# A change to a kernel

A Trainium2 kernel in raw Bass. Each change is traced through the code before it is run; then its result is given, and at the end why.

## The inputs

From the reference program:

~~~python
D_MODEL = 1024
BATCH = 1
SEQ = 256
DEPTH = 2
GRID_W = 64
CTX_LEN = 256
D_INNER = 2 * D_MODEL
SSD_WIDTH = D_INNER // 2
SSD_HEAD_DIM = 64
SSD_HEADS = SSD_WIDTH // SSD_HEAD_DIM
SSD_GROUPS = 2
SSD_STATE = 128
SSD_TAPS = 5
SSD_CHUNK = 128
CONF_WIDTH = D_INNER // 4
CONF_TAPS = 31
SC_WIDTH = D_INNER // 4
SC_TAPS = 3
D_FF = 2816
N_MOD = 9
MACARON_WEIGHT = 0.5
EPS = 1e-6
GN = SSD_GROUPS * SSD_STATE
XBC_WIDTH = SSD_WIDTH + 2 * GN
SSD_IN = XBC_WIDTH + 2 * SSD_HEADS
IN_WIDTH = SSD_IN + SSD_WIDTH + 2 * CONF_WIDTH + 3 * SC_WIDTH
kernel_name = "hybrid_ssd_conformer_shortconv_dit_block"
_drawn_inputs = setup_inputs
def setup_inputs(seed: int = 0) -> dict:
    key = jax.random.key(seed)
    ks = iter(jax.random.split(key, 32))
    nrm = lambda shape, s: jax.random.normal(next(ks), shape, jnp.float32) * s
    L = DEPTH
    dt0 = jnp.exp(jax.random.uniform(next(ks), (L, 2, SSD_HEADS), jnp.float32, np.log(1e-3), np.log(1e-1)))
    return {
        'x': nrm((BATCH, SEQ, D_MODEL), 1.0),
        'c': nrm((BATCH, D_MODEL), 1.0),
        'ctx': nrm((BATCH, CTX_LEN, D_MODEL), 1.0),
        'c_ctx': nrm((D_MODEL,), 1.0),
        'w_mod': nrm((L, D_MODEL, N_MOD * D_MODEL), D_MODEL ** -0.5),
        'b_mod': nrm((L, N_MOD * D_MODEL), 0.02),
        'norm_pre': 1.0 + nrm((L, 3, D_MODEL), 0.05),
        'norm_post': 1.0 + nrm((L, 3, D_MODEL), 0.05),
        'ffn_w_gate': nrm((L, 2, D_MODEL, D_FF), D_MODEL ** -0.5),
        'ffn_w_up': nrm((L, 2, D_MODEL, D_FF), D_MODEL ** -0.5),
        'ffn_w_down': nrm((L, 2, D_FF, D_MODEL), D_FF ** -0.5),
        'w_in': nrm((L, D_MODEL, IN_WIDTH), D_MODEL ** -0.5),
        'ssd_conv_w': nrm((L, SSD_TAPS, XBC_WIDTH), SSD_TAPS ** -0.5),
        'ssd_conv_b': nrm((L, XBC_WIDTH), 0.02),
        'ssd_dt_bias': dt0 + jnp.log(-jnp.expm1(-dt0)),
        'ssd_a_log': jnp.log(jax.random.uniform(next(ks), (L, 2, SSD_HEADS), jnp.float32, 1.0, 16.0)),
        'ssd_d': 1.0 + nrm((L, SSD_HEADS), 0.1),
        'ssd_norm': 1.0 + nrm((L, SSD_WIDTH), 0.05),
        'conf_conv_w': nrm((L, CONF_TAPS, CONF_WIDTH), CONF_TAPS ** -0.5),
        'conf_conv_b': nrm((L, CONF_WIDTH), 0.02),
        'conf_ln_g': 1.0 + nrm((L, CONF_WIDTH), 0.05),
        'conf_ln_b': nrm((L, CONF_WIDTH), 0.02),
        'sc_conv_w': nrm((L, SC_TAPS, SC_WIDTH), SC_TAPS ** -0.5),
        'sc_conv_b': nrm((L, SC_WIDTH), 0.02),
        'w_out': nrm((L, D_INNER, D_MODEL), D_INNER ** -0.5),
    }
def setup_inputs(seed=0):
    import zlib
    import numpy as np
    out = dict(_drawn_inputs(seed))
    spreads = {}
    factors = {'ssd_conv_b': 7.398,
     'ssd_d': 6.263,
     'ssd_norm': 3.129,
     'conf_conv_b': 8.0,
     'conf_ln_g': 5.852,
     'conf_ln_b': 35.163,
     'sc_conv_b': 7.854,
     'ctx': 4.19}
    for name, (base, spread) in spreads.items():
        noise = np.random.default_rng([zlib.crc32(name.encode()), seed]).standard_normal(out[name].shape)
        drawn = base * np.exp(spread * noise) if base else spread * noise
        out[name] = jnp.asarray(drawn.astype(out[name].dtype))
    for name, factor in factors.items():
        out[name] = (out[name] * factor).astype(out[name].dtype)
    return out
~~~

## The kernel

This version passes the check below. Parts that the changes do not touch are left out, as marked.

~~~python
from contextlib import ExitStack
import concourse.bass as bass
from concourse import mybir
F32 = mybir.dt.float32
F32R = mybir.dt.float32r
ALU = mybir.AluOpType
ACT = mybir.ActivationFunctionType
P = 128
CTX = 256
TOK = 512
TT = TOK // P
GRID = 64
EPS = 1e-6
FULL = (0, TOK)
LATENT = (CTX, TOK - CTX)
class Signal:
    def __init__(self, sem):
        self.sem, self.base, self.count = sem, 0, 0
# ... lines 19 to 21 left out
    def at(self, k):
        return k + self.base if not isinstance(k, int) or k > 0 else self.base
# ... lines 24 to 38 left out
def load_panel(K, sp, slot, src, kn):
    sp.dma_start(K.raw[:, slot, 0:kn, :], src).then_inc(K.raw_full[slot].inc(16), 16)
def weight_hi(K, act, panel_k, slot, half, kn, nth):
    act.wait_ge(K.raw_full[slot].sem, K.raw_full[slot].landed(panel_k))
    act.wait_ge(K.half_done.sem, K.half_done.at(nth - 1))
    ins = K.nc.scalar.activation(K.wh[:, half, 0:kn, :], K.raw[:, slot, 0:kn, half * P:half * P + P],
                                 ACT.Copy)
    ins.then_inc(K.hi_done.inc(), 1)
def weight_lo(K, dve, slot, half, kn, nth):
    dve.wait_ge(K.hi_done.sem, K.hi_done.at(nth + 1))
    ins = K.nc.vector.tensor_tensor(K.wl[:, half, 0:kn, :], K.raw[:, slot, 0:kn, half * P:half * P + P],
                                    r32(K.wh[:, half, 0:kn, :]), ALU.subtract)
    ins.then_inc(K.lo_done.inc(), 1)
def split_ahead_act(K, act):
    act.wait_ge(K.raw_full[0].sem, K.raw_full[0].own())
    act.wait_ge(K.half_done.sem, K.half_done.own())
    for half in range(2):
        ins = K.nc.scalar.activation(K.wh[:, half, :, :], K.raw[:, 0, :, half * P:half * P + P], ACT.Copy)
        ins.then_inc(K.hi_done.inc(), 1)
def split_ahead_dve(K, dve):
    for half in range(2):
        dve.wait_ge(K.hi_done.sem, K.hi_done.own(1 - half))
        ins = K.nc.vector.tensor_tensor(K.wl[:, half, :, :], K.raw[:, 0, :, half * P:half * P + P],
                                        r32(K.wh[:, half, :, :]), ALU.subtract)
        ins.then_inc(K.lo_done.inc(), 1)
def product_half(K, pe, bank, half, kn, xh, xl, tok, first, last, nth, ready=None, after_k=None):
    t0, tn = tok
    pe.wait_ge(K.lo_done.sem, K.lo_done.at(nth + 1))
    for k in range(kn):
        if ready:
            pe.wait_ge(ready[0].sem, ready[0].at(ready[1] + k + 1))
        h, l = xh(k)[:, t0:t0 + tn], xl(k)[:, t0:t0 + tn]
        K.nc.tensor.matmul(bank[:, 0:tn], K.wh[:, half, k, :], h, start=first and k == 0, stop=False)
        K.nc.tensor.matmul(bank[:, 0:tn], K.wh[:, half, k, :], l, start=False, stop=False)
        ins = K.nc.tensor.matmul(bank[:, 0:tn], K.wl[:, half, k, :], h, start=False, stop=last and k == kn - 1)
        if after_k and k < kn - 1:
            after_k(k)
    ins.then_inc(K.half_done.inc(), 1)
# ... lines 77 to 82 stand in the diff
            if not 0 <= k < 8:
                continue
            pe.wait_ge(K.ul_ready.sem, K.ul_ready.at(k + 1))
            h, l, bank = uh[:, k, t0:t0 + tn], ul[:, k, t0:t0 + tn], banks[half]
            K.nc.tensor.matmul(bank[:, 0:tn], K.wh[:, half, k, :], h, start=k == 0, stop=False)
            K.nc.tensor.matmul(bank[:, 0:tn], K.wh[:, half, k, :], l, start=False, stop=False)
            ins = K.nc.tensor.matmul(bank[:, 0:tn], K.wl[:, half, k, :], h, start=False, stop=k == 7)
            if k == 7:
                ins.then_inc(K.half_done.inc(), 1)
def load_mod(K, sp, w_mod, q, panel):
    sp.wait_ge(K.mod_lo.sem, K.mod_lo.at(2 * panel))
    sp.dma_start(K.raw_mod[:, :, :], panel_src(w_mod, 0, 8, P * q)).then_inc(K.mod_full.inc(16), 16)
def mod_hi(K, act, h, parity, panel):
    act.wait_ge(K.mod_full.sem, K.mod_full.landed(panel + 1))
    act.wait_ge(K.mod_mm.sem, K.mod_mm.at(h))
    ins = K.nc.scalar.activation(K.mod_split[:, 0], K.raw_mod[:, :, parity * P:parity * P + P], ACT.Copy)
    ins.then_inc(K.mod_hi_done.inc(), 1)
def mod_lo(K, dve, h, parity):
    dve.wait_ge(K.mod_hi_done.sem, K.mod_hi_done.at(h + 1))
    ins = K.nc.vector.tensor_tensor(K.mod_split[:, 1], K.raw_mod[:, :, parity * P:parity * P + P],
                                    r32(K.mod_split[:, 0]), ALU.subtract)
    ins.then_inc(K.mod_lo.inc(), 1)
COND_AT = P - 4
def mod_mm(K, pe, h, split, group, group_h):
    pe.wait_ge(K.mod_lo.sem, K.mod_lo.at(h + 1))
    if h == group_h and group:
        pe.wait_ge(K.mod_row.sem, K.mod_row.at(group))
    row, parity = 4 * ((h - group_h) // 2), h % 2
    for k in range(8):
        cond = K.cond[:, COND_AT + P * k - row:COND_AT + P * k - row + P]
        out = K.bank[4][:, parity * 2 * P:(parity + 1) * 2 * P].rearrange("p (w n) -> p w n", w=2)
        ins = K.nc.tensor.matmul(out, cond, split[:, :, k, :], start=h == group_h and k == 0, stop=True, skip_group_check=True)
# ... lines 115 to 123 left out
def mod_turn_pe(K, pe, group):
    pe.wait_ge(K.mod_row.sem, K.mod_row.at(group + 1))
    pe.wait_ge(K.mod_evac.sem, K.mod_evac.at(2 * group))
    for t in range(2):
        ins = K.nc.tensor.transpose(K.bank[7][:, t * P:t * P + P], K.rows[:, t * P:t * P + P], K.ident[:, :])
    ins.then_inc(K.mod_fold.inc(), 1)
def mod_out_dve(K, dve, layer, q, panels, group):
# ... lines 131 to 133 left out
    bias = K.par[:, layer, 0, q:q + 2 * panels].rearrange("p (j t) -> p t j", t=2)
# ... lines 135 to 141 left out
def sums_pe(K, pe, src, tok, first, last):
    for t in range(tok[1] // P):
        ins = K.nc.tensor.matmul(K.bank[5][:, t:t + 1], src[:, t * P:t * P + P], K.ones[:, 0:1],
                                 start=first and t == 0, stop=last, skip_group_check=True)
    ins.then_inc(K.stat_done.inc(), 1)
def pair_sums_dve(K, dve, squares, tok, i, nth):
    a, b = squares[:, 2 * i, 0:tok[1]], squares[:, 2 * i + 1, 0:tok[1]]
    dve.wait_ge(K.square_ready.sem, K.square_ready.at(8 * nth + 2 * i + 2))
    K.nc.vector.tensor_tensor(a, a, b, ALU.add).then_inc(K.pair_ready.inc(), 1)
def pair_sums_pe(K, pe, squares, tok, nth):
    for i in range(4):
        pe.wait_ge(K.pair_ready.sem, K.pair_ready.at(4 * nth + i + 1))
        sums_pe(K, pe, squares[:, 2 * i, :], tok, i == 0, i == 3)
def rstd_act(K, act, tok, width, stats, nth):
    n = tok[1] // P
    act.wait_ge(K.stat_done.sem, K.stat_done.at(stats))
    ins = K.nc.scalar.activation(K.ms[:, 0:n], K.bank[5][:, 0:n], ACT.Sqrt, scale=1.0 / width, bias=K.eps[:, 0:1])
    ins.then_inc(K.ms_ready.inc(), 1)
def rstd_dve(K, dve, tok, nth):
    n = tok[1] // P
    dve.wait_ge(K.ms_ready.sem, K.ms_ready.at(nth))
    if nth > 1:
        dve.wait_ge(K.rb_ready.sem, K.rb_ready.at(nth - 1))
    K.nc.vector.reciprocal(K.rstd[:, 0:n], K.ms[:, 0:n]).then_inc(K.rstd_ready.inc(), 1)
def rstd_pe(K, pe, tok, nth):
    pe.wait_ge(K.rstd_ready.sem, K.rstd_ready.at(nth))
    for t in range(tok[1] // P):
        ins = K.nc.tensor.matmul(K.bank[6][:, t * P:t * P + P], K.rstd[:, t:t + 1].to_broadcast([P, P]), K.ident[:, :],
                                 start=True, stop=True)
    ins.then_inc(K.rb_ready.inc(), 1)
def next_rms_act(K, act, tok, squares, nth):
    t0, tn = tok
    act.wait_ge(K.turn.sem, K.turn.at(1 + PACKS + 8))
    for j in range(8):
        act.wait_ge(K.res_ready.sem, K.res_ready.at(j + 1))
        ins = K.nc.scalar.activation(squares[:, j, 0:tn], K.res[:, j, t0:t0 + tn], ACT.Square)
        ins.then_inc(K.square_ready.inc(), 1)
    rstd_act(K, act, tok, 1024, 4, nth)
def next_rms_pe(K, pe, tok, squares, nth):
    pair_sums_pe(K, pe, squares, tok, 0)
    rstd_pe(K, pe, tok, nth)
def next_rms_dve(K, dve, tok, squares, nth):
    for i in range(4):
        pair_sums_dve(K, dve, squares, tok, i, 0)
    rstd_dve(K, dve, tok, nth)
# ... lines 187 to 199 left out
def pre_gain_dve(K, dve, layer, which):
# ... lines 201 to 205 left out
    g = K.par[:, layer, 0, 72 + 8 * which:80 + 8 * which].unsqueeze(2).to_broadcast([P, 8, 2])
    nc.vector.tensor_tensor(K.gain[:, :, :], K.gain[:, :, :], g, ALU.mult).then_inc(K.dve_step.inc(), 1)
def prenorm_dve(K, dve, layer, which, tok, un_buf, uh, ul):
    t0, tn = tok
    nc = K.nc
    def normed(j):
        dve.wait_ge(K.ul_ready.sem, K.ul_ready.own())
        ins = nc.vector.tensor_tensor(un_buf[:, j % 2, 0:tn], K.res[:, j, t0:t0 + tn], K.bank[6][:, 0:tn], ALU.mult)
# ... lines 214 to 216 left out
        if j < 7:
            normed(j + 1)
        dve.wait_ge(K.uh_ready.sem, K.uh_ready.at(j + 1))
        ins = nc.vector.tensor_tensor(ul[:, j, t0:t0 + tn], un_buf[:, j % 2, 0:tn], r32(uh[:, j, t0:t0 + tn]), ALU.subtract)
        ins.then_inc(K.ul_ready.inc(), 1)
def post_gain_dve(K, dve, layer, which, weight):
    nc = K.nc
    gate = K.mod[:, layer, 8 * (3 * which + 2):8 * (3 * which + 3), :]
    dve.wait_ge(K.mod_evac.sem, K.mod_evac.own())
    nc.vector.tensor_scalar(K.pgain[:, :, :], gate, weight, None, ALU.mult).then_inc(K.dve_step.inc(), 1)
    dve.wait_ge(K.dve_step.sem, K.dve_step.own())
    g = K.par[:, layer, 0, 96 + 8 * which:104 + 8 * which].unsqueeze(2).to_broadcast([P, 8, 2])
    nc.vector.tensor_tensor(K.pgain[:, :, :], K.pgain[:, :, :], g, ALU.mult).then_inc(K.pgain_ready.inc(), 1)
def post_tile_act(K, act, bank, j, tok, y):
    t0, tn = tok
    if j >= 2:
        act.wait_ge(K.sq_added.sem, K.sq_added.at(j - 1))
    K.nc.scalar.activation(K.sq[:, min(j, 1), 0:tn], bank[:, 0:tn], ACT.Square).then_inc(K.sq_ready.inc(), 1)
    for s in range(2):
        if s * CTX >= t0:
            a = s * CTX - t0
            ins = K.nc.scalar.activation(y[:, j, a:a + CTX], bank[:, a:a + CTX], ACT.Copy, scale=K.pgain[:, j, s:s + 1])
    ins.then_inc(K.y_ready.inc(), 1)
def post_tile_dve(K, dve, j, tok):
    dve.wait_ge(K.sq_ready.sem, K.sq_ready.at(j + 1))
    if j >= 2:
        dve.wait_ge(K.sq_added.sem, K.sq_added.at(j - 1))
    total, more = K.sq[:, 0, 0:tok[1]], K.sq[:, 1, 0:tok[1]]
# ... lines 245 to 255 stand in the diff
    own = 0
    for j in range(8):
        if j in POOL_TILES:
            K.nc.vector.tensor_tensor(y[:, j, 0:tn], y[:, j, 0:tn], K.bank[6][:, 0:tn], ALU.mult).then_inc(K.yr_ready.inc(), 1)
            continue
        part = K.bank[own][:, 0:tn]
        own += 1
        K.nc.vector.tensor_tensor(part, y[:, j, 0:tn], K.bank[6][:, 0:tn], ALU.mult).then_inc(K.yb_ready.inc(), 1)
# ... lines 264 to 273 stand in the diff
        pool.wait_ge(K.yr_ready.sem, K.yr_ready.at(n + 1))
        ins = K.nc.gpsimd.tensor_tensor(K.res[:, j, t0:t0 + tn], K.res[:, j, t0:t0 + tn], y[:, j, 0:tn], ALU.add)
# ... lines 276 to 292 stand in the diff
        self.K, self.w, self.parts, self.xh, self.xl, self.tok, self.xtok, self.y = K, w, parts, xh, xl, tok, xtok, y
        self.order = order
        self.halves, self.panels, self.stats, self.norms = halves, panels, stats, norms
        self.mods, self.mod_h, self.mod_layer, self.mod_q = mods, mod_h, mod_layer, mod_q
        self.next_norm, self.norm_follows, self.gain = next_norm, bool(next_norm), gain
        self.mod_group = 1 if mod_h else 0
        self.kstart = [sum(parts[:n]) for n in range(len(parts))]
        self.n_panels = len(order)
        self.first = [p == min(q for q in range(len(order)) if order[q][0] == order[p][0]) for p in range(len(order))]
        self.last = [p == max(q for q in range(len(order)) if order[q][0] == order[p][0]) for p in range(len(order))]
    def src(self, p):
        pair, part = self.order[p]
        return panel_src(self.w, self.kstart[part], self.parts[part], 2 * P * pair), self.parts[part]
    def sp(self, sp, following):
        K = self.K
        for p in range(self.n_panels):
            if p < self.mods // 2:
                load_mod(K, sp, K.w_mod[self.mod_layer], self.mod_q + 2 * p, self.mod_h // 2 + p)
            if p + 2 < self.n_panels:
                src, kn = self.src(p + 2)
            elif p + 2 - self.n_panels < len(following):
                src, kn = following[p + 2 - self.n_panels]
            else:
                continue
            sp.wait_ge(K.lo_done.sem, K.lo_done.at(self.halves + 2 * p + 2))
            load_panel(K, sp, p % 2, src, kn)
    def pe(self, pe, bank_free, before, ready):
        K, n = self.K, 0
        for p, (pair, part) in enumerate(self.order):
            k0 = self.kstart[part]
            for half in range(2):
                j = 2 * pair + half
                if self.first[p] and pair >= 2:
                    pe.wait_ge(K.y_ready.sem, K.y_ready.at(j - 3))
                elif self.first[p]:
                    bank_free(pair)
                before(n)
                product_half(K, pe, K.bank[2 * (pair % 2) + half], half, self.parts[part], lambda k: self.xh(k0 + k),
                             lambda k: self.xl(k0 + k), self.xtok, self.first[p], self.last[p], self.halves + n,
                             ready.get(n))
                h = self.mod_h + n
                if n < self.mods:
                    mod_mm(K, pe, h, K.mod_split, self.mod_group, self.mod_h)
                if n == 0 and self.mod_group:
                    mod_turn_pe(K, pe, 0)
# ... lines 338 to 345 stand in the diff
    def act(self, act, skip=0):
        K = self.K
        for n in range(2 * self.n_panels + 2):
            p, half, h = n // 2, n % 2, self.mod_h + n
            if skip <= n < 2 * self.n_panels:
                weight_hi(K, act, self.panels + p // 2, p % 2, half, self.parts[self.order[p][1]], self.halves + n)
            if n == 2:
                act.wait_ge(K.pgain_ready.sem, K.pgain_ready.at(1))
            if 1 <= n <= self.mods:
                mod_hi(K, act, h - 1, 1 - half, (h - 1) // 2)
            if n >= 2 and self.last[p - 1]:
                j = 2 * self.order[p - 1][0] + half
                act.wait_ge(K.half_done.sem, K.half_done.at(self.halves + n - 1))
                post_tile_act(K, act, K.bank[2 * (j // 2 % 2) + j % 2], j, self.tok, self.y)
        rstd_act(K, act, self.tok, 1024, self.stats + 1, self.norms)
        if self.norm_follows:
            split_ahead_act(K, act)
            residual_rms_act(K, act, self.tok, self.y, self.stats + 1, self.norms + 1)
    def dve(self, dve, skip=0):
        K = self.K
        for n in range(2 * self.n_panels + 2):
            p, half, h = n // 2, n % 2, self.mod_h + n
            if skip <= n < 2 * self.n_panels:
                weight_lo(K, dve, p % 2, half, self.parts[self.order[p][1]], self.halves + n)
            if n >= 2 and self.last[p - 1] and self.order[p - 1][0] + half:
                post_tile_dve(K, dve, 2 * self.order[p - 1][0] + half, self.tok)
            if 1 <= n <= self.mods:
                mod_lo(K, dve, h - 1, 1 - half)
            if n == 0 and self.mod_group:
                mod_rows_dve(K, dve, self.mod_h - 1, 0)
            if n == 1:
                if self.mod_group:
                    mod_out_dve(K, dve, self.mod_layer, self.mod_q - self.mod_h, self.mod_h // 2, 0)
                self.gain(dve)
            if n == 2 and self.next_norm:
                pre_gain_dve(K, dve, *self.next_norm)
            if self.mods and n == self.mods + 1:
# ... lines 383 to 392 stand in the diff
    w_gate, w_up, w_down = K.w_gate[layer, ff], K.w_up[layer, ff], K.w_down[layer, ff]
    w_mod = K.w_mod[mod_layer] if mod_layer is not None else None
    t0, tn = tok
    FT = K.d_ff // P
    pairs = FT // 2
    with ExitStack() as mem:
        tag = f"{layer}{which}"
        if mods_loop or mods_down:
            K.raw_mod = mem.enter_context(nc.sbuf_tensor("raw_mod" + tag, [P, 8, 2 * P], F32))
            K.mod_split = mem.enter_context(nc.sbuf_tensor("mod_split" + tag, [P, 2, 8, P], F32R))
            K.rows = mem.enter_context(nc.sbuf_tensor("mod_rows" + tag, [P, 2 * P], F32))
        hh = mem.enter_context(nc.sbuf_tensor("hh" + tag, [P, FT, tn], F32R))
        with ExitStack() as under:
            hf = under.enter_context(nc.sbuf_tensor("hf" + tag, [P, FT, tn], F32))
        hl = mem.enter_context(nc.sbuf_tensor("hl" + tag, [P, FT, tn], F32R))
        with ExitStack() as up_mem:
            uh = up_mem.enter_context(nc.sbuf_tensor("uh" + tag, [P, 8, TOK], F32R))
            ul = up_mem.enter_context(nc.sbuf_tensor("ul" + tag, [P, 8, TOK], F32R))
            sil = up_mem.enter_context(nc.sbuf_tensor("sil" + tag, [P, 2, TOK], F32))
        y = mem.enter_context(nc.sbuf_tensor("y" + tag, [P, 8, TOK], F32))
        out = OutProduct(K, w_down, (8, 8, FT - 16), [(pair, part) for pair in range(4) for part in range(3)], lambda k: hh[:, k, :], lambda k: hl[:, k, :], tok, (0, tn), y,
                         4 * pairs, pairs, 0, 1, next_norm,
                         lambda dve: post_gain_dve(K, dve, layer, which, 0.5), mods_down, 4 * pairs if mods_loop else 0, mod_layer,
                         mod_q + (4 * pairs if mods_loop else 0))
        block = mem.enter_context(nc.Block(no_gpsimd_drain=True))
        @block.sync
        def _(sp):
            def next_panels(i, gate, up):
                sp.wait_ge(K.lo_done.sem, K.lo_done.at(4 * i + 2))
# ... lines 422 to 435 left out
        def _(pe):
# ... lines 437 to 450 left out
            def bank_free(pair):
                read = (K.silu_done, K.prod_done)[pair]
# ... lines 453 to 458 left out
        def _(pool):
            residual_pool(K, pool, tok, y)
        @block.scalar
        def _(act):
# ... lines 463 to 500 left out
        def _(dve):
# ... lines 502 to 551 left out
        steps, at = [], 0
# ... lines 553 to 570 left out
HALVES = [(kind, 2 * pair + half) for kind, pair in
# ... lines 572 to 587 left out
def reads(n, who):
    return sum(READER[kind] == who for kind, _ in HALVES[:n + 1])
# ... lines 590 to 597 left out
def mix_in(K, M, layer, last, following):
# ... lines 599 to 603 left out
    with ExitStack() as mem:
        def sb(name, shape, dt=F32):
            return mem.enter_context(nc.sbuf_tensor(f"{name}_{layer}", shape, dt))
        uh, ul = sb("mix_uh", [P, 8, TOK], F32R), sb("mix_ul", [P, 8, TOK], F32R)
        cpad = sb("conf_pad", [P, 2, TOK // GRID, GRID + 2 * CONF_HALO])
        conf = M.yc
        spc = sb("sc_pad_ctx", [P, 2, CTX + 2])
        spx = sb("sc_pad_x", [P, 2, TOK - CTX + 2 * GRID])
        gate = sb("gate", [P, 2, TOK])
        with ExitStack() as early:
            def sb_early(name, shape, dt=F32):
                return early.enter_context(nc.sbuf_tensor(f"{name}_{layer}", shape, dt))
            bpad = sb_early("xbc_pad", [P, 2, 2, CTX + 4])
            acc = sb_early("conv_acc", [P, 2, TOK])
# ... lines 618 to 620 left out
        spare = K.sq[:, :, :].rearrange("p b n -> p (b n)")
# ... lines 622 to 624 left out
        dtr = spare[0:32, 0:TOK]
# ... lines 626 to 642 left out
        par = K.par[:, layer]
# ... lines 644 to 647 left out
        def _(sp):
# ... lines 649 to 671 left out
        def _(pool):
# ... lines 673 to 687 left out
        def _(pe):
            def scan_steps():
# ... lines 690 to 692 left out
                for seq in plan.seqs:
                    for c in range(CHUNKS):
# ... lines 695 to 697 left out
                        for j in range(8):
                            ins = nc.tensor.transpose(K.bank[4 + j // 4][:, j % 4 * P:j % 4 * P + P], fm(j, t), K.ident[:, :])
# ... lines 700 to 703 left out
                        for g in range(2):
                            ins = nc.tensor.transpose(K.bank[7][:, g * P:g * P + P], fm(8 + g, t), K.ident[:, :])
# ... lines 706 to 723 left out
                    for c in range(CHUNKS):
# ... lines 725 to 731 left out
                        def y_turn(g):
                            pe.wait_ge(K.ytm_ready.sem, K.ytm_ready.at(gs + g + 1))
                            pe.wait_ge(K.g_ready.sem, K.g_ready.at(gs + g))
                            for i in range(4):
                                h = GH * g + 2 * i
                                ins = nc.tensor.transpose(K.bank[7][:, i * P:i * P + P],
                                                          ytm[:, h:h + 2, :].rearrange("p h n -> p (h n)"), K.ident[:, :])
# ... lines 739 to 771 left out
            for n, (kind, tile) in enumerate(HALVES):
# ... lines 773 to 776 left out
                if n == Z_AT:
                    for _ in scan:
# ... lines 779 to 792 left out
                if n == DT_AT:
                    pe.wait_ge(K.dt_rows.sem, K.dt_rows.at(1))
                    for t in range(TT):
                        ins = nc.tensor.transpose(K.bank[4][:, 32 * t:32 * t + 32], dtr[:, t * P:t * P + P], K.ident[0:32, 0:32])
                    ins.then_inc(K.dt_raw.inc(), 1)
                if n == DT_AT + 4:
                    pe.wait_ge(K.dt_ready.sem, K.dt_ready.at(1))
                    for d in range(2):
                        nc.tensor.matmul(K.bank[4][:, 64 * d:64 * d + 64], K.tri[:, d, :], a[:, :, d, :], start=True, stop=True)
# ... lines 802 to 804 left out
                if n == DT_AT + 6:
                    pe.wait_ge(K.cum_read.sem, K.cum_read.at(1))
                    ins = nc.tensor.transpose(K.bank[4][:, 2 * P:3 * P], cum[:, :, :, :].rearrange("p d t h -> p (d t h)"), K.ident[:, :])
# ... lines 808 to 813 left out
                if n in (LN_SQ, LN_SQ + 1):
                    for t in (0, 1) if n == LN_SQ else (2, 3):
                        pe.wait_ge(K.sq_ready.sem, K.sq_ready.at(t + 1))
                        sums_pe(K, pe, K.sq[:, t % 2, :], part, t == 0, t == GRP_T - 1)
            rstd_pe(K, pe, part, 1)
        @block.scalar
        def _(act):
# ... lines 821 to 853 left out
            for n in range(NH + 2):
# ... lines 855 to 859 left out
                if n >= 2:
# ... lines 861 to 874 left out
                    elif kind == "xbc":
# ... lines 876 to 878 left out
                        nc.scalar.activation(acc[:, tile % 2, :], bank[:, :], ACT.Identity, scale=par[:, 2, 24 + tile:25 + tile],
                                             bias=par[:, 2, 60 + tile:61 + tile])
# ... lines 881 to 904 left out
                if n in (LN_SQ, LN_SQ + 1):
                    for t in (0, 1) if n == LN_SQ else (2, 3):
                        act.wait_ge(K.cent_ready.sem, K.cent_ready.at(t + 1))
                        act.wait_ge(K.stat_done.sem, K.stat_done.at(t - 1))
                        ins = nc.scalar.activation(K.sq[:, t % 2, 0:pn], conf[:, t, p0:p0 + pn], ACT.Square)
                        ins.then_inc(K.sq_ready.inc(), 1)
                if SCAN_AT < n <= Z_AT:
                    for _ in range(steps_per_half + (SCAN_LEAD if n == SCAN_AT + 1 else 0)):
                        next(scan, None)
                if n == Z_AT:
                    for _ in scan:
                        pass
            rstd_act(K, act, part, GRP_T * P, GRP_T, 1)
            split_ahead_act(K, act)
            for t in range(GRP_T):
                act.wait_ge(K.ln_ready.sem, K.ln_ready.at(t + 1))
                ins = nc.scalar.activation(conf[:, t, p0:p0 + pn], conf[:, t, p0:p0 + pn], ACT.Silu,
                                           scale=par[:, 2, 76 + t:77 + t], bias=par[:, 2, 80 + t:81 + t])
                ins.then_inc(K.act_step.inc(), 1)
        @block.vector
        def _(dve):
            V = nc.vector
            flat = lambda ap: ap.rearrange("p t d h -> p (t d h)")
            def scan_steps():
                dve.wait_ge(K.xbc_out.sem, K.xbc_out.at(XBC_T))
                turns = states = units = offs = gs = 0
                for seq in plan.seqs:
# ... lines 932 to 960 left out
                    for c in range(CHUNKS):
# ... lines 962 to 977 left out
                        for d in range(2):
                            ins = V.tensor_tensor(cbt[:, d, :, :], K.bank[7][:, 0:2 * P].rearrange("p (g l) -> p g l", g=2),
                                                  K.tri[:, d, :].unsqueeze(1).to_broadcast([P, 2, P]), ALU.mult)
# ... lines 981 to 1013 left out
            def taps(tensors, steps, signal=None):
                for k in steps:
                    for i, (out, src, weights, bias) in enumerate(tensors):
# ... lines 1017 to 1022 left out
            def conf_taps(pair, k):
                tensors = []
                for t in (2 * pair, 2 * pair + 1):
                    weights = lambda k, t=t: par[:, 1, 4 * k + t:4 * k + t + 1]
                    bias = par[:, 2, 72 + t:73 + t]
# ... lines 1028 to 1031 left out
            conv = [(pair, k) for pair in range(GRP_T // 2) for k in range(CONF_TAPS)]
            def conf_next(n):
                if conv and n > FIRST_VALUE[conv[0][0]] + 2:
                    pair, k = conv.pop(0)
                    if k == 0:
                        dve.wait_ge(K.dve_read.sem, K.dve_read.own())
                    conf_taps(pair, k)
            for n in range(NH + 2):
# ... lines 1040 to 1046 left out
                if n >= 2:
# ... lines 1048 to 1054 left out
                    if kind in ("value", "sc_h"):
# ... lines 1056 to 1067 left out
                        else:
# ... lines 1069 to 1071 left out
                            ins = nc.vector.tensor_tensor(spx[:, tile % 2, GRID:GRID + CTX], bank[:, CTX - p0:TOK - p0],
                                                          g[:, CTX - p0:TOK - p0], ALU.mult)
                        ins.then_inc(K.dve_read.inc(), 1)
                    elif kind == "sc_b":
                        j, buf = tile, tile % 2
                        dve.wait_ge(K.dve_read.sem, K.dve_read.own())
                        weights, bias = lambda k: par[:, 2, 84 + 4 * k + j:85 + 4 * k + j], par[:, 2, 96 + j:97 + j]
                        ctx = (M.ys[:, j, 0:CTX], lambda k: spc[:, buf, k:k + CTX], weights, bias)
                        lat = (M.ys[:, j, CTX:TOK], lambda k: spx[:, buf, k * GRID:k * GRID + CTX], weights, bias)
# ... lines 1081 to 1089 left out
                if n == DT_AT + 3:
                    dve.wait_ge(K.dt_out.sem, K.dt_out.own())
                    raw = M.dt[:, :, :].rearrange("p t h -> p (t h)")
                    V.scalar_tensor_tensor(flat(t_abs[:]), raw, -1.0, raw, ALU.mult, ALU.max).then_inc(K.dt_abs.inc(), 1)
# ... lines 1094 to 1113 left out
                    ins = V.scalar_tensor_tensor(flat(dt[:]), raw, 0.0, flat(t_ln[:]), ALU.max, ALU.add)
# ... lines 1115 to 1129 left out
                if n <= SCAN_AT:
                    for _ in range(TAPS_DT[last] if n == DT_AT + 2 else TAPS_XBC[last]):
                        conf_next(n)
                if n == SCAN_AT + 1:
                    for _ in range(SCAN_LEAD):
# ... lines 1135 to 1140 left out
                if n == Z_AT:
                    for _ in scan:
# ... lines 1143 to 1155 left out
                if n >= 2 and HALVES[n - 2][0] == "xbc":
# ... lines 1157 to 1159 left out
                    for k in (0, 1, 3, 4):
# ... lines 1161 to 1163 left out
                        ins = nc.vector.scalar_tensor_tensor(view, bpad[:, t % 2, :, k:k + CTX], par[:, 2, 12 * k + t:12 * k + t + 1],
                                                             view, ALU.mult, ALU.add)
                    ins.then_inc(K.xbc_conv.inc(), 1)
            rstd_dve(K, dve, part, 1)
# ... lines 1168 to 1175 left out
def mix_out(K, M, layer, last, following):
    nc = K.nc
    tok = LATENT if last else FULL
    t0, tn = tok
    with ExitStack() as mem:
        def sb(name, shape, dt=F32):
            return mem.enter_context(nc.sbuf_tensor(f"{name}_{layer}", shape, dt))
        xh, xl = sb("out_xh", [P, 16, TOK], F32R), sb("out_xl", [P, 16, TOK], F32R)
        y = sb("mix_y", [P, 8, TOK])
# ... lines 1185 to 1188 left out
        gain = K.par[:, layer, 2, 100:108]
        conv = lambda i: (M.yc if i < GRP_T else M.ys)[:, i % GRP_T, t0:t0 + tn]
        @block.sync
        def _(sp):
            out.sp(sp, following)
        @block.tensor
        def _(pe):
            def norm(n):
                if n == 3:
                    pair_sums_pe(K, pe, y, tok, 0)
                    rstd_pe(K, pe, tok, 1)
            out.pe(pe, lambda pair: None, norm, {0: (K.xl_ready, 0), 4: (K.xl_ready, 8)})
        @block.gpsimd
        def _(pool):
            residual_pool(K, pool, tok, y)
        @block.scalar
        def _(act):
            for i in range(8):
                nc.scalar.activation(xh[:, 8 + i, t0:t0 + tn], conv(i), ACT.Copy).then_inc(K.xh_ready.inc(), 1)
            for j in range(8):
                ins = nc.scalar.activation(y[:, j, 0:tn], M.xbc[:, j, t0:t0 + tn], ACT.Square)
                ins.then_inc(K.square_ready.inc(), 1)
                if j == 3:
                    weight_hi(K, act, 0, 1, 0, 8, 2)
            rstd_act(K, act, tok, 8 * P, 4, 1)
# ... lines 1214 to 1222 left out
        def _(dve):
# ... lines 1224 to 1231 left out
            for i in range(4):
                pair_sums_dve(K, dve, y, tok, i, 0)
            rstd_dve(K, dve, tok, 1)
# ... lines 1235 to 1249 left out
def mixer(K, layer, last, following):
    nc = K.nc
    M = Kern()
    with ExitStack() as mem:
        def sb(name, shape, dt=F32):
            return mem.enter_context(nc.sbuf_tensor(f"{name}_{layer}", shape, dt))
        M.xbc = sb("xbc", [P, XBC_T, TOK])
        M.yc, M.ys = sb("yc", [P, GRP_T, TOK]), sb("ys", [P, GRP_T, TOK])
        M.dt = sb("dt_raw", [P, TT, 32])
        w_out_first = [(panel_src(K.w_out[layer], 8 * part, 8, 2 * P * pair), 8) for pair, part in MIX_ORDER[:2]]
        mix_in(K, M, layer, last, w_out_first)
        mix_out(K, M, layer, last, following)
PACKS = 3
# ... lines 1263 to 1280 left out
def opening(K, following):
    nc, I = K.nc, K.inputs
    L = K.layers
    with ExitStack() as mem:
        xt = mem.enter_context(nc.sbuf_tensor("xt", [P, TT, 8 * P], F32))
        pr = mem.enter_context(nc.sbuf_tensor("pr", [P, L * PACKS, P], F32))
        cr = mem.enter_context(nc.sbuf_tensor("cr", [16, P], F32))
        stage = mem.enter_context(nc.sbuf_tensor("stage", [P, 6, 8, 2 * P], F32))
        split = mem.enter_context(nc.sbuf_tensor("mod_split", [P, 4, 2, 8, P], F32R))
        K.rows = mem.enter_context(nc.sbuf_tensor("mod_rows", [P, 2 * P], F32))
        block = mem.enter_context(nc.Block(no_gpsimd_drain=True))
        x_tiles = [I["ctx"][0, t * P:(t + 1) * P, :] for t in range(2)] + [I["x"][0, t * P:(t + 1) * P, :] for t in range(2)]
        squares = xt[:, :, :].rearrange("p t (h n) -> p (t h) n", n=TOK)
        def raw_mod(h):
            panel = K.raw[:, h // 2] if h < 4 else stage[:, h // 2 - 2]
            return panel[:, :, h % 2 * P:h % 2 * P + P]
        @block.sync
        def _(sp):
# ... lines 1299 to 1307 left out
            for layer in range(1, L):
                for pack, row, src in param_rows(K, layer):
                    dst = pr[row:row + src.shape[0], layer * PACKS + pack, :]
# ... lines 1311 to 1317 left out
            for slot, panel in enumerate(following):
# ... lines 1319 to 1321 left out
        def _(pool):
# ... lines 1323 to 1327 left out
            nc.gpsimd.memset(K.ident[:, :], 0.0).then_inc(K.const_step.inc(), 1)
            nc.gpsimd.memset(K.tri[:, 0, :], 1.0).then_inc(K.const_step.inc(), 1)
            nc.gpsimd.memset(K.tri[:, 1, :], 1.0).then_inc(K.const_step.inc(), 1)
# ... lines 1331 to 1334 left out
            select(K.ident[:, :], line, 0, 1, ALU.not_equal, 1.0, n).then_inc(K.const_step.inc(), 1)
            for d, (step, mult) in enumerate((([[1, P]], -1), (line, 1))):
                select(K.tri[:, d, :], step, 0, mult, ALU.is_ge, 0.0, n).then_inc(K.const_step.inc(), 1)
        @block.tensor
        def _(pe):
            def params(layer):
                for n in range(PACKS):
                    rows = PACK_ROWS[n]
                    at = layer * PACKS + n
# ... lines 1344 to 1347 left out
                    ins = nc.tensor.transpose(K.bank[1 + at % 2][:, 0:rows], pr[0:rows, at, :], K.ident[0:rows, 0:rows])
                    ins.then_inc(K.turn.inc(), 1)
            def mods(first):
                for h in range(first, first + 8):
                    mod_mm(K, pe, h, split[:, h % 4], 0, 0)
            pe.wait_ge(K.const_step.sem, K.const_step.at(9))
            pe.wait_ge(K.cond_in.sem, K.cond_in.at(32))
            nc.tensor.transpose(K.bank[0][:, 0:16], cr[:, :], K.ident[0:16, 0:16]).then_inc(K.turn.inc(), 1)
# ... lines 1356 to 1360 left out
            for j in range(8):
                if j >= 4:
                    pe.wait_ge(K.res_ready.sem, K.res_ready.at(j - 3))
                elif j == 0:
                    pe.wait_ge(K.turned.sem, K.turned.at(1 + PACKS))
                for t in range(TT):
                    ins = nc.tensor.transpose(K.bank[j % 4][:, t * P:t * P + P], xt[:, t, j * P:j * P + P], K.ident[:, :])
# ... lines 1368 to 1375 left out
        def _(act):
            def params(layer):
                for n in range(PACKS):
                    rows, at = PACK_ROWS[n], layer * PACKS + n
                    act.wait_ge(K.turn.sem, K.turn.at(2 + at + (8 if layer else 0)))
                    ins = nc.scalar.activation(K.par[:, layer, n, 0:rows], K.bank[1 + at % 2][:, 0:rows], ACT.Copy)
                    ins.then_inc(K.turned.inc(), 1)
            def mods(first):
                for h in range(first, first + 8):
# ... lines 1385 to 1387 left out
                    ins = nc.scalar.activation(split[:, h % 4, 0], raw_mod(h), ACT.Copy)
# ... lines 1389 to 1402 left out
            for j in range(8):
                act.wait_ge(K.turn.sem, K.turn.at(2 + PACKS + j))
                nc.scalar.activation(K.res[:, j, :], K.bank[j % 4][:, :], ACT.Copy).then_inc(K.res_ready.inc(), 1)
# ... lines 1406 to 1411 left out
        def _(dve):
# ... lines 1413 to 1416 left out
            dve.wait_ge(K.turned.sem, K.turned.at(1 + PACKS))
            for h in range(16):
# ... lines 1419 to 1421 left out
                ins = nc.vector.tensor_tensor(split[:, h % 4, 1], raw_mod(h), r32(split[:, h % 4, 0]), ALU.subtract)
# ... lines 1423 to 1430 left out
                d = K.dload[h, :, :].rearrange("p l (j two) -> p l two j", two=2)[:, :, half, :]
                nc.vector.tensor_copy(K.dskip[h, :, :], d).then_inc(K.small_seen.inc(), 1)
    K.end_phase()
def closing(K):
    nc = K.nc
    with ExitStack() as mem:
        ot = mem.enter_context(nc.sbuf_tensor("ot", [P, 2, 8 * P], F32))
        block = mem.enter_context(nc.Block(no_gpsimd_drain=True))
        @block.tensor
        def _(pe):
            pe.wait_ge(K.res_ready.sem, K.res_ready.own())
            for t in range(2):
                for g in range(2):
                    for q in range(4):
                        j = 4 * g + q
                        ins = nc.tensor.transpose(K.bank[2 * t + g][:, q * P:q * P + P],
                                                  K.res[:, j, CTX + t * P:CTX + t * P + P], K.ident[:, :])
                    ins.then_inc(K.turn.inc(), 1)
        @block.scalar
        def _(act):
            for n in range(4):
                act.wait_ge(K.turn.sem, K.turn.at(n + 1))
                ins = nc.scalar.activation(ot[:, n // 2, n % 2 * 512:n % 2 * 512 + 512], K.bank[n][:, :], ACT.Copy)
                ins.then_inc(K.turned.inc(), 1)
        @block.sync
        def _(sp):
            for t in range(2):
                sp.wait_ge(K.turned.sem, K.turned.at(2 * t + 2))
# ... lines 1459 to 1464 stand in the diff
    K.layers = inputs["w_mod"].shape[0]
    K.d_ff = inputs["ffn_w_gate"].shape[3]
    K.w_mod, K.w_gate, K.w_up, K.w_down = (inputs[n] for n in ("w_mod", "ffn_w_gate", "ffn_w_up", "ffn_w_down"))
    K.w_in, K.w_out = inputs["w_in"], inputs["w_out"]
    assert inputs["w_mod"].shape[1] == 8 * P and K.d_ff % (2 * P) == 0 and 16 * P < K.d_ff <= 24 * P
    L = K.layers
    with ExitStack() as ctx:
        def sb(name, shape, dt=F32):
            return ctx.enter_context(nc.sbuf_tensor(name, shape, dt))
        K.signals = []
        def signal(name):
            K.signals.append(Signal(ctx.enter_context(nc.semaphore(name))))
            return K.signals[-1]
        K.a_exp = signal("a_exp")
        K.act_read = signal("act_read")
        K.act_step = signal("act_step")
        K.b_ready = signal("b_ready")
        K.b_turned = signal("b_turned")
        K.cb_mm = signal("cb_mm")
        K.cb_ready = signal("cb_ready")
        K.cent_ready = signal("cent_ready")
        K.cond_in = signal("cond_in")
        K.cond_ready = signal("cond_ready")
        K.const_step = signal("const_step")
        K.conv_done = signal("conv_done")
        K.cum_read = signal("cum_read")
        K.cum_ready = signal("cum_ready")
        K.decay_ready = signal("decay_ready")
        K.cumt_mm = signal("cumt_mm")
        K.cumt_out = signal("cumt_out")
        K.cumt_saved = signal("cumt_saved")
        K.decay_in = [signal(f"decay_in{n}") for n in range(DECAYS)]
        K.dt_abs = signal("dt_abs")
        K.dt_exp = signal("dt_exp")
        K.dt_ln = signal("dt_ln")
        K.dt_out = signal("dt_out")
        K.dt_mm = signal("dt_mm")
        K.dt_rows = signal("dt_rows")
        K.dt_raw = signal("dt_raw")
        K.dt_ready = signal("dt_ready")
        K.dt_u = signal("dt_u")
        K.dtw_hi = signal("dtw_hi")
        K.dtw_in = signal("dtw_in")
        K.dtw_ready = signal("dtw_ready")
        K.dve_read = signal("dve_read")
        K.dve_step = signal("dve_step")
        K.e_ready = signal("e_ready")
        K.g_ready = signal("g_ready")
        K.half_done = signal("half_done")
        K.hh_done = signal("hh_done")
        K.hi_done = signal("hi_done")
        K.hl_done = signal("hl_done")
        K.ln_ready = signal("ln_ready")
        K.lo_done = signal("lo_done")
        K.m_ready = signal("m_ready")
        K.mean_ready = signal("mean_ready")
        K.mod_evac = signal("mod_evac")
        K.mod_fold = signal("mod_fold")
        K.mod_hi_done = signal("mod_hi_done")
        K.mod_lo = signal("mod_lo")
        K.mod_mm = signal("mod_mm")
        K.mod_row = signal("mod_row")
        K.mod_row_hi = signal("mod_row_hi")
        K.ms_ready = signal("ms_ready")
        K.off_mm = signal("off_mm")
        K.off_used = signal("off_used")
        K.pads_zero = signal("pads_zero")
        K.params_in = signal("params_in")
        K.params_late = signal("params_late")
        K.pgain_ready = signal("pgain_ready")
        K.prod_done = signal("prod_done")
        K.rb_ready = signal("rb_ready")
        K.res_ready = signal("res_ready")
        K.res_tail = signal("res_tail")
        K.yr_ready = signal("yr_ready")
        K.yb_ready = signal("yb_ready")
        K.square_ready = signal("square_ready")
        K.pair_ready = signal("pair_ready")
        K.rstd_ready = signal("rstd_ready")
        K.silu_done = signal("silu_done")
        K.small_in = signal("small_in")
        K.small_seen = signal("small_seen")
        K.sq_ready = signal("sq_ready")
        K.sq_added = signal("sq_added")
        K.st_ready = signal("st_ready")
        K.stat_done = signal("stat_done")
        K.state_mm = signal("state_mm")
        K.stored = signal("stored")
        K.turn = signal("turn")
        K.turned = signal("turned")
        K.uh_ready = signal("uh_ready")
        K.ul_ready = signal("ul_ready")
        K.un_ready = signal("un_ready")
        K.x_in = signal("x_in")
        K.xbc_conv = signal("xbc_conv")
        K.xbc_out = signal("xbc_out")
        K.xd_ready = signal("xd_ready")
        K.xs_turned = signal("xs_turned")
        K.xw_ready = signal("xw_ready")
        K.y_mm = signal("y_mm")
        K.y_ready = signal("y_ready")
        K.y_turned = signal("y_turned")
        K.z_used = signal("z_used")
        K.xh_ready = signal("xh_ready")
        K.xl_ready = signal("xl_ready")
        K.yn_ready = signal("yn_ready")
        K.ytm_ready = signal("ytm_ready")
        K.raw_full = [signal(f"raw_full{n}") for n in range(2)]
# ... lines 1573 to 1583 stand in the diff
        K.cond = sb("cond", [P, COND_AT + 8 * P], F32R)
        K.gain, K.pgain = sb("gain", [P, 8, 2]), sb("pgain", [P, 8, 2])
        K.ms, K.rstd, K.eps = sb("ms", [P, TT]), sb("rstd", [P, TT]), sb("eps", [P, 16])
        K.ident, K.ones = sb("ident", [P, P]), sb("ones", [P, P])
        K.tri = sb("tri", [P, 2, P])
# ... lines 1589 to 1594 stand in the diff
        for layer in range(L):
            last = layer == L - 1
            feed_forward(K, layer, 0, FULL, layer, 16 if layer == 0 else 68, layer == 0,
                         12 if layer == 0 else 4, mixer_first(K, layer), (layer, 1))
            mixer(K, layer, last, ff_first(layer, 1))
            after = ff_first(layer + 1, 0) if not last else []
            feed_forward(K, layer, 2, LATENT if last else FULL, None if last else layer + 1, 0, not last,
                         0 if last else 24, after, None if last else (layer + 1, 0))
        closing(K)
NAMES = ["x", "c", "ctx", "c_ctx", "w_mod", "b_mod", "norm_pre", "norm_post", "ffn_w_gate", "ffn_w_up", "ffn_w_down",
         "w_in", "ssd_conv_w", "ssd_conv_b", "ssd_dt_bias", "ssd_a_log", "ssd_d", "ssd_norm", "conf_conv_w",
         "conf_conv_b", "conf_ln_g", "conf_ln_b", "sc_conv_w", "sc_conv_b", "w_out"]
def kernel(**inputs):
    import numpy as np
    import concourse.bacc as bacc
    from concourse.bass_utils import run_bass_kernel_spmd
    nc = bacc.Bacc("TRN2", target_bir_lowering=False, num_devices=1)
    arrays, aps = {}, {}
    for name in NAMES:
        a = np.ascontiguousarray(inputs[name])
        arrays[f"in_{name}"] = a
        aps[name] = nc.dram_tensor(f"in_{name}", a.shape, mybir.dt.from_np(a.dtype), kind="ExternalInput").ap()
    out = nc.dram_tensor("out_x", inputs["x"].shape, F32, kind="ExternalOutput").ap()
    hybrid_block(nc, aps, out)
    return run_bass_kernel_spmd(nc, [arrays], core_ids=[0]).results[0]["out_x"]
~~~

## The check

Each version is built for the chip and then run in the instruction-level simulator with its race detector on. The run must end, and the outputs must be finite and agree with the reference within bounds. A version can fail by a data race, a semaphore race, a deadlock, NaN or inf, wrong values, a read of memory that it has not written, or a refusal by the build. The simulator fills memory that was never written with NaN and refuses most reads of bytes that still belong to an earlier tile.

## Change 1, to the kernel above

~~~diff
--- before.py
+++ after.py
@@ -77,6 +77,7 @@
 def product_first_pair(K, pe, banks, uh, ul, tok):
     t0, tn = tok
     behind = 3
+    warm_pe(K, 5)
     pe.wait_ge(K.lo_done.sem, K.lo_done.at(2))
     for step in range(8 + behind):
         for half, k in ((0, step), (1, step - behind)):
@@ -245,11 +246,9 @@
     K.nc.vector.tensor_tensor(total, total, more, ALU.add).then_inc(K.sq_added.inc(), 1)
 POOL_TILES = (0, 1, 3, 4, 6)
 OWN_TILES = (2, 5, 7)
-def residual_dve(K, dve, tok, y, nth, norm_follows, norms_before):
+SQUARE_ORDER = (0, 2, 1, 3, 5, 4, 6, 7)
+def residual_dve(K, dve, tok, y, nth):
     t0, tn = tok
-    def pair(i):
-        if norm_follows:
-            pair_sums_dve(K, dve, y, tok, i, norms_before)
     rstd_dve(K, dve, tok, nth)
     dve.wait_ge(K.y_ready.sem, K.y_ready.at(8))
     dve.wait_ge(K.rb_ready.sem, K.rb_ready.at(nth))
@@ -264,10 +263,6 @@
         dve.wait_ge(K.yb_ready.sem, K.yb_ready.at(own))
         ins = K.nc.vector.tensor_tensor(K.res[:, j, t0:t0 + tn], K.res[:, j, t0:t0 + tn], part, ALU.add)
         ins.then_inc(K.res_tail.inc(), 1)
-        if j == 5:
-            pair(0)
-    for i in range(1, 4):
-        pair(i)
 def residual_pool(K, pool, tok, y):
     t0, tn = tok
     for n, j in enumerate(POOL_TILES):
@@ -276,17 +271,25 @@
         ins.then_inc(K.res_ready.inc(), 1)
 def residual_rms_act(K, act, tok, y, stats, nth):
     t0, tn = tok
-    for j in range(8):
+    for j in SQUARE_ORDER:
         if j in POOL_TILES:
             act.wait_ge(K.res_ready.sem, K.res_ready.at(POOL_TILES.index(j) + 1))
         else:
             act.wait_ge(K.res_tail.sem, K.res_tail.at(OWN_TILES.index(j) + 1))
         ins = K.nc.scalar.activation(y[:, j, 0:tn], K.res[:, j, t0:t0 + tn], ACT.Square)
         ins.then_inc(K.square_ready.inc(), 1)
-    rstd_act(K, act, tok, 1024, stats + 4, nth)
+    rstd_act(K, act, tok, 1024, stats + 8, nth)
 def residual_rms_pe(K, pe, tok, y, nth, norms_before):
-    pair_sums_pe(K, pe, y, tok, norms_before)
+    warm_pe(K, 4)
+    for n, j in enumerate(SQUARE_ORDER):
+        pe.wait_ge(K.square_ready.sem, K.square_ready.at(8 * norms_before + n + 1))
+        sums_pe(K, pe, y[:, j, :], tok, n == 0, n == 7)
+    warm_pe(K, 1)
     rstd_pe(K, pe, tok, nth)
+def warm_pe(K, n):
+    for _ in range(n):
+        K.nc.tensor.matmul(K.bank[4][:, 0:PACKS * P], K.ident[:, :], K.par[:, 0, :, :].rearrange("p n r -> p (n r)"),
+                           start=True, stop=True)
 class OutProduct:
     def __init__(self, K, w, parts, order, xh, xl, tok, xtok, y, halves, panels, stats, norms, next_norm, gain, mods=0,
                  mod_h=0, mod_layer=0, mod_q=0):
@@ -338,8 +341,10 @@
                 if self.mods and n == min(self.mods + 1, 2 * self.n_panels - 1):
                     mod_turn_pe(K, pe, self.mod_group)
                 n += 1
+        warm_pe(K, 2)
         pe.wait_ge(K.sq_added.sem, K.sq_added.at(7))
         sums_pe(K, pe, K.sq[:, 0, :], self.tok, True, True)
+        warm_pe(K, 1)
         rstd_pe(K, pe, self.tok, self.norms)
         if self.norm_follows:
             residual_rms_pe(K, pe, self.tok, self.y, self.norms + 1, self.norms - 1)
@@ -383,10 +388,10 @@
                 mod_rows_dve(K, dve, self.mod_h + self.mods - 1, self.mod_group)
         if self.mods:
             mod_out_dve(K, dve, self.mod_layer, self.mod_q, self.mods // 2, self.mod_group)
-        residual_dve(K, dve, self.tok, self.y, self.norms, self.norm_follows, self.norms - 1)
+        residual_dve(K, dve, self.tok, self.y, self.norms)
         if self.norm_follows:
+            rstd_dve(K, dve, self.tok, self.norms + 1)
             split_ahead_dve(K, dve)
-            rstd_dve(K, dve, self.tok, self.norms + 1)
 def feed_forward(K, layer, which, tok, mod_layer, mod_q, mods_loop, mods_down, following, next_norm):
     nc = K.nc
     ff = which // 2
@@ -1459,6 +1464,7 @@
                 sp.dma_start(K.out[0, t * P:(t + 1) * P, :], ot[:, t, :]).then_inc(K.stored.inc(16), 16)
             sp.wait_ge(K.stored.sem, K.stored.at(32))
     K.end_phase()
+FILLER = 80
 def hybrid_block(nc, inputs, out):
     K = Kern()
     K.nc, K.inputs, K.out = nc, inputs, out
@@ -1573,11 +1579,6 @@
         K.mod_full = signal("mod_full")
         K.stage_full = [signal(f"stage_full{n}") for n in range(6)]
         K.bank = [ctx.enter_context(nc.psum_tensor(f"bank{n}", [P, 512], F32)) for n in range(8)]
-        K.res = sb("res", [P, 8, TOK])
-        K.raw = sb("raw", [P, 2, 8, 2 * P])
-        K.split = sb("split", [P, 2, 2, 8, P], F32R)
-        K.wh, K.wl = K.split[:, 0], K.split[:, 1]
-        K.sq = sb("sq", [P, 2, TOK])
         K.par = sb("par", [P, L, PACKS, P])
         K.mod = sb("mod", [P, L, 72, 2])
         K.condf = sb("condf", [P, 8, 2])
@@ -1589,6 +1590,12 @@
         K.dskip = sb("dskip", [P, L, 8])
         K.dload = sb("dload", [P, L, 16])
         K.dtb, K.alog = sb("dtb", [P, L, 32]), sb("alog", [P, L, 32])
+        sb("filler", [P, FILLER])
+        K.res = sb("res", [P, 8, TOK])
+        K.raw = sb("raw", [P, 2, 8, 2 * P])
+        K.split = sb("split", [P, 2, 2, 8, P], F32R)
+        K.wh, K.wl = K.split[:, 0], K.split[:, 1]
+        K.sq = sb("sq", [P, 2, TOK])
         def ff_first(layer, ff):
             return [(panel_src(w[layer, ff], 0, 8, 0), 8) for w in (K.w_gate, K.w_up)]
         opening(K, ff_first(0, 0))
~~~

### Trace

1. The diff, hunk by hunk.
- `product_first_pair`: `warm_pe(K, 5)` before the `lo_done` wait; writes `K.bank[4]`.
- `residual_dve`: the `pair(i)` calls go, and with them the `square_ready` waits and `pair_ready` increments; `SQUARE_ORDER` is added.
- `residual_rms_act`: squares in `SQUARE_ORDER`; the `stat_done` target becomes `stats + 8`.
- `residual_rms_pe`: eight `sums_pe` calls gated by `square_ready`, with `warm_pe` 4 before and 1 after.
- `warm_pe`: an fp32 matmul, `K.ident` by `K.par[:, 0]`, into `K.bank[4][:, 0:384]`, with no wait and no increment.
- `OutProduct.pe`: `warm_pe` 2 before the `sq_added` wait, 1 after `sums_pe`.
- `OutProduct.dve`: `rstd_dve` moves ahead of `split_ahead_dve`.
- Allocation: `filler` of 80 fp32, and `res`, `raw`, `split`, `sq` move behind the small tensors.

2. Operands of `warm_pe`. The output is 3 × 128 = 384 fp32 columns, inside one 512-column bank. Both inputs are fp32 in SBUF, [128,128] and [128,384]. The shapes are legal.

3. Counts of `stat_done`. In `feed_forward`, `stats` is 0. The post-norm `sums_pe` raises it to 1, matching `rstd_act(..., self.stats + 1, ...)`. The eight new calls give 2 to 9. `residual_rms_act` receives `stats + 1` = 1 and waits for 1 + 8 = 9. The counts agree. `start` is set only for n = 0, t = 0 and clears the written-bits of bank 5; columns 1 to 3 then overwrite on n = 0 and add afterwards.

4. Counts of `square_ready`. In `feed_forward`, `norms_before` is 0: n = 0 waits for 1 (j = 0), n = 1 for 2 (j = 2), n = 4 for 5 (j = 5), n = 7 for 8 (j = 7). ScalarE increments in the same `SQUARE_ORDER`, so each wait names the tile read. In `mix_out` eight earlier squares exist and `norms_before` is 1, so the waits run 9 to 16; the `OutProduct` call there is left out, but `norm` performs norm 1 first, which fits.

5. Is bank 5 overwritten while `rstd_act` reads it? The first new `sums_pe` waits for a square, which ScalarE issues after `res_ready`, which follows `yr_ready`, `rb_ready`, `rstd_ready` and `ms_ready`. That chain of semaphores closes it.

6. Overwriting `y[:, j]` with the square. For a Pool tile, `res_ready` comes from the instruction that reads `y[:, j]`. For an own tile, `res_tail` follows `yb_ready`, raised by the read of `y[:, j]`. Both hold in any order of j.

7. The VectorE reorder. `rstd_dve` with nth = 2 waits for `ms_ready` 2 and `rb_ready` 1. `ms_ready` 2 needs the squares, which need `res_tail` 1 to 3, all issued earlier on VectorE. ScalarE's `split_ahead_act` waits on `raw_full` and `half_done`, not on `split_ahead_dve`. No cycle forms. The removed `square_ready` waits guarded only the removed additions.

8. Bank 4: who else uses it? `mod_mm` accumulates into it and `mod_rows_dve` reads it; `mod_mm` for a new group waits `mod_row.at(group)` for that reason. Take the first `feed_forward` (layer 0, `mods_down` = 12). `mod_mm` runs for n = 0 to 11. `mod_turn_pe` runs at n = min(13, 23) = 13 and waits `K.mod_row.at(group + 1)`. By the name and by the use in `mod_mm`, that increment marks the rows as taken out of bank 4; the body of `mod_rows_dve` is left out. All warm matmuls of `OutProduct.pe` follow n = 23 on TensorE, after that wait. Closed. With `mods_down` = 4 the turn is at n = 5, likewise.

9. The case `mods_down` = 24 (layer 0, second feed-forward). FT = 22, `n_panels` = 12, so n ends at 23 and the turn is at min(25, 23) = 23, right after `mod_mm` for h = 67. Its wait on `mod_row` still precedes `warm_pe(K, 2)`. On VectorE, `mod_rows_dve` runs at n = 25, inside `range(26)`. Bank 4 is therefore read out before the warm writes; `mod_turn_pe` itself writes bank 7 from `K.rows`.

10. `warm_pe(K, 5)` at the head of a phase. It sits before any wait in `product_first_pair`. In `feed_forward`, the first `mod_mm` of group 0 comes later on TensorE with `start=True` at h = `group_h`, k = 0, and the Trainium skill, page "TensorE: Matmul & The Clock Gate", states that matmuls start and end in program order. That start clears the bank's bits, so the warm data is overwritten, not added to; every `mod_mm` write covers 128 partitions. Earlier readers of bank 4 belong to the previous block: in `opening`, `mod_rows_dve` is followed by `mod_turn_pe` with its wait. In `mix_in`, bank 4 is written again by TensorE from `DT_AT - 1` on, before its readers run. In `mix_out`, `mods` defaults to 0 and no printed line reads bank 4.

11. Is all of `K.par[:, 0]` written? The writer in `opening` is `activation(K.par[:, layer, n, 0:rows], K.bank[...][:, 0:rows], ACT.Copy)` with `rows = PACK_ROWS[n]`. `warm_pe` reads all 128 columns of all three packs. The printed reads bound the packs from below. Pack 0: 72 modulation columns, `72 + 8 * which` up to 96, `96 + 8 * which` up to 120. Pack 1: `4 * k + t` with k = 30, t = 3 gives 123, so 124 columns. Pack 2: 60 taps, 12 biases to 72, then 72, 76, 80, 84 to 96, 96 to 100, and `100:108`, so 108 columns.

12. The value of `PACK_ROWS` is left out. The printed code transposes `pr[0:rows, at, :]` with `K.ident[0:rows, 0:rows]` and copies only `0:rows`, a per-pack count, and the parameters fill 120, 124 and 108 rows. With those counts, columns 120 to 127, 124 to 127 and 108 to 127 have no printed writer; the printed memsets cover `ident` and `tri` only. `K.par` is a persistent tensor, now allocated first, so those bytes were never written. The suspicion stands: the first `warm_pe` reads 8 + 4 + 20 = 32 such columns per partition.

13. What follows from that read? The simulator either refuses it as a read of unwritten memory, or supplies NaN. With NaN, columns 120 to 127, 252 to 255 and 364 to 383 of bank 4 become NaN. By step 10, later users start fresh groups: `mod_mm` covers columns 0 to 511 through both parities, and the `mix_in` transposes and matmuls write the columns later read. The NaN would not reach the output, but it would stand in the matmul's input and in PSUM.

14. Space. The growth is 320 bytes per partition; the total cannot be formed, since many tensors are left out. The moved tensors keep their shapes and writers, and every start stays 4-byte aligned.

15. Weighing. Counts, waits and the order on bank 4 close on printed lines. The one open fault is the read of `K.par[:, 0]` beyond `0:rows`, met on every schedule at the first `warm_pe(K, 5)` in layer 0. It would be absent only if all three packs were written to 128 columns, which no printed line does. A race on bank 4 ranks below, as only possible through omitted lines. The forecast is a failure by a read of never-written memory, with NaN on the way or a pass as the alternatives.

Verdict before the run: it reads memory that it has not written, or goes out of bounds (chance of passing: 36 in 100).

### Result

The version read memory that it had not written, or went out of bounds.

~~~text
RuntimeError: Attempt to read data for sbuf tensor par (id: 6) accessed memory that's partially uninitialized
~~~

## Trying a fix

Steps 11 to 13 already found this fault. The message names the tensor `par` (id 6) as partially uninitialized. `warm_pe` reads all 128 columns of each pack of `K.par[:, 0]`, while `opening` copies only `0:rows`. The message gives no columns, so the 32 per partition remain the trace's count.

~~~diff
--- before.py
+++ after.py
@@ -289,6 +289,6 @@
 def warm_pe(K, n):
     for _ in range(n):
-        K.nc.tensor.matmul(K.bank[4][:, 0:PACKS * P], K.ident[:, :], K.par[:, 0, :, :].rearrange("p n r -> p (n r)"),
-                           start=True, stop=True)
+        K.nc.tensor.matmul(K.bank[4][:, 0:PACKS * P].rearrange("p (w n) -> p w n", w=PACKS), K.ident[:, :],
+                           K.ident[:, :].unsqueeze(1).to_broadcast([P, PACKS, P]), start=True, stop=True)
 class OutProduct:
     def __init__(self, K, w, parts, order, xh, xl, tok, xtok, y, halves, panels, stats, norms, next_norm, gain, mods=0,
~~~

Every warm matmul now reads only `K.ident`, whose memset covers all 128 columns and which `opening` finishes before its first transpose. The output keeps 384 columns, and no count or allocation changes. The new risk is the form of the operand: a broadcast moving input with three dimensions, although `mod_mm` passes three and `rstd_pe` a broadcast stationary input. A race on bank 4 through left-out lines could also have been hidden; both risks look small. Chance of passing: 85 in 100.

The patched version passed the check.

The run confirms that the read of `par` was the fault and that a broadcast `K.ident` is accepted as the moving input; the patched version was not run on a chip. The patch cures the fault: all warm matmuls keep their places and 384 columns, now reading 128 written columns three times. It gives up only the parameters as throwaway data. The 32 columns are an upper bound, because `PACK_ROWS` is left out. No other printed line needs mending.

## Why change 1 failed

The rule comes from the check: a plain matmul's read of an SBUF range that holds any unwritten bytes is refused, whatever becomes of the product. Before the change the same `0:rows` writer was harmless, because the printed readers take narrower slices, such as `100:108`.

On a chip (not run) likely only the checker objects: the product is a throwaway in bank 4, and the printed later users overwrite it. The Trainium skill, page "PSUM — Partial Sum Buffer", states that a first matmul clears the bank's written-bits, so later writes replace stale data.

The trace in hindsight. The forecast was right, by the right cause. Steps 11 and 12 decided it. Step 12's counts of written columns (120, 124, 108) are lower bounds from printed reads, so its gap of 32 is an upper bound; the exact gap is unconfirmed. The result settles step 13's doubt, refusal rather than NaN, and step 15's, since `par` is not fully written. Steps 4, 8, 9 and 10 rested on left-out lines. The patched version keeps the unguarded writes to bank 4 that step 15 ranked as a possible race, and the simulator raised none.

To carry over. When a dummy or warm-up instruction takes an existing tensor as a throwaway operand, compare the range it reads with the slices that the writers fill, such as `0:rows`; a discarded result does not excuse a read of unwritten bytes.
